# A change to a kernel

A Trainium2 kernel in raw Bass. Each change is traced through the code before it is run; then its result is given, and at the end why.

## The inputs

From the reference program:

~~~python
D_MODEL = 1024
BATCH = 1
SEQ = 2048
DEPTH = 1
CHUNK = 64
N_META = 16
PAD_FRONT = CHUNK - N_META
NORM_EPS = 1e-6
ROPE_THETA = 10000.0
NEG_INF = -1e30
ATT_HEADS = 8
ATT_KV_HEADS = 2
ATT_GROUP = ATT_HEADS // ATT_KV_HEADS
ATT_HEAD_DIM = 64
ATT_WIDTH = ATT_HEADS * ATT_HEAD_DIM
WINDOW = 128
WINDOW_CHUNKS = WINDOW // CHUNK
GLA_HEADS = 4
GLA_DK = 64
GLA_DV = 128
GLA_WIDTH = GLA_HEADS * GLA_DV
GLA_KEY_WIDTH = GLA_HEADS * GLA_DK
GLA_GATE_RANK = 16
GLA_GATE_TAU = 16.0
MIX_WIDTH = ATT_WIDTH + GLA_WIDTH
FFN_HIDDEN = ((8 * D_MODEL + 3 * 256 - 1) // (3 * 256)) * 256
ATT_KV_WIDTH = ATT_KV_HEADS * ATT_HEAD_DIM
IN_PROJ_WIDTH = SPLIT_POINTS[-1] + GLA_GATE_RANK
kernel_name = "hymba_gla_swa_sink_hybrid"
_drawn_inputs = setup_inputs
def setup_inputs(seed: int = 0) -> dict:
    key = jax.random.key(seed)
    ks = jax.random.split(key, 16)
    f32 = jnp.float32
    def nrm(k, shape, scale):
        return jax.random.normal(k, shape, f32) * scale
    def gain(k, shape):
        return 1.0 + 0.02 * jax.random.normal(k, shape, f32)
    return {
        "x": nrm(ks[0], (BATCH, SEQ, D_MODEL), 1.0),
        "meta_tokens": nrm(ks[1], (N_META, D_MODEL), 1.0),
        "mix_norm_g": gain(ks[2], (DEPTH, D_MODEL)),
        "w_in": nrm(ks[3], (DEPTH, D_MODEL, IN_PROJ_WIDTH), D_MODEL ** -0.5),
        "w_gla_gate": nrm(ks[4], (DEPTH, GLA_GATE_RANK, GLA_KEY_WIDTH), GLA_GATE_RANK ** -0.5),
        "b_gla_gate": nrm(ks[5], (DEPTH, GLA_KEY_WIDTH), 0.1),
        "attn_sinks": nrm(ks[6], (DEPTH, ATT_HEADS), 0.5),
        "attn_out_norm_g": gain(ks[7], (DEPTH, ATT_WIDTH)),
        "gla_out_norm_g": gain(ks[8], (DEPTH, GLA_WIDTH)),
        "w_out": nrm(ks[9], (DEPTH, MIX_WIDTH, D_MODEL), MIX_WIDTH ** -0.5),
        "ffn_norm_g": gain(ks[10], (DEPTH, D_MODEL)),
        "w_ffn_gate": nrm(ks[11], (DEPTH, D_MODEL, FFN_HIDDEN), D_MODEL ** -0.5),
        "w_ffn_up": nrm(ks[12], (DEPTH, D_MODEL, FFN_HIDDEN), D_MODEL ** -0.5),
        "w_ffn_down": nrm(ks[13], (DEPTH, FFN_HIDDEN, D_MODEL), FFN_HIDDEN ** -0.5),
        "final_norm_g": gain(ks[14], (D_MODEL,)),
    }
def setup_inputs(seed=0):
    import zlib
    import numpy as np
    out = dict(_drawn_inputs(seed))
    spreads = {}
    factors = {'b_gla_gate': 3.369,
     'attn_sinks': 8.0,
     'attn_out_norm_g': 4.836,
     'gla_out_norm_g': 8.0,
     'ffn_norm_g': 4.841,
     'final_norm_g': 2.868}
    for name, (base, spread) in spreads.items():
        noise = np.random.default_rng([zlib.crc32(name.encode()), seed]).standard_normal(out[name].shape)
        drawn = base * np.exp(spread * noise) if base else spread * noise
        out[name] = __import__('jax').numpy.asarray(drawn.astype(out[name].dtype))
    for name, factor in factors.items():
        out[name] = (out[name] * factor).astype(out[name].dtype)
    return out
~~~

## The kernel

This version passes the check below. Parts that the changes do not touch are left out, as marked.

~~~python
from contextlib import ExitStack
import concourse.bass as bass
from concourse import mybir
F32 = mybir.dt.float32
F32R = mybir.dt.float32r
ALU = mybir.AluOpType
ACT = mybir.ActivationFunctionType
AX = mybir.AxisListType
P = 128
D = 1024
KT = D // P
SEQ = 2048
CHUNK = 64
META = 16
TILES = SEQ // P
EPS = 1e-6
MASKED = -1e30
HEADS, KV_HEADS, HD = 8, 2, 64
GLA_HEADS, DK, DV, RANK = 4, 64, 128, 16
QK_SCALE = HD ** -0.5
HIDDEN = 2816
HT = HIDDEN // P
Z, K, V, Q, R = range(5)
WIDTH = [GLA_HEADS * DK + RANK, 2 * KV_HEADS * HD + GLA_HEADS * DK, GLA_HEADS * DV, HEADS * HD, GLA_HEADS * DV]
START = [sum(WIDTH[:g]) for g in range(5)]
ORDER = [Z, K, Q, V, R]
W_ORDER = [Z, K, V, Q, R]
STAGE = 7
KEYS = 2 * CHUNK + CHUNK + META
PREV, MKEY = 2 * CHUNK, 3 * CHUNK
KEYS2 = KEYS - P
BLK = 512
BLOCKS = SEQ // BLK
RING = 4
DOWN_PARTS = [8, 8, HT - 16]
UNITS_GU = 2 * HT
UNITS_DOWN = 3 * KT
UNITS = KT + UNITS_GU + UNITS_DOWN
AHEAD = 2
FIRST_DOWN = KT + UNITS_GU
def n_ev(g, n):
    return n + 2 if g in (Z, K, V) else n + 1
def phase_a(nc, sbuf, psum, sem, dram):
    (x_tok, x_tiles, meta_tok, meta_feat, w_in, g_in, w_gate, sinks, consts, rope, rope_meta, mixed) = dram
# ... lines 45 to 52 left out
    kv = [sbuf(f"kv{i}", [P, 512], F32) for i in range(2)]
    vg = sbuf("vg", [P, 512], F32)
    q = sbuf("q", [P, 512], F32)
    rg = sbuf("rg", [P, 512], F32)
    qz = sbuf("qz", [P, WIDTH[Z]], F32)
    mz = sbuf("mz", [META, RANK], F32)
# ... lines 59 to 68 left out
    stage = [work[:, 512 * i:512 * i + 512] for i in range(STAGE)]
# ... lines 70 to 87 left out
    stat = sbuf("stat", [P, 96], F32)
    x_ss, x_v, x_y, x_w, r_x = stat[:, 0:2], stat[:, 2:3], stat[:, 3:4], stat[:, 4:5], stat[:, 6:8]
# ... lines 90 to 92 left out
    proj = [psum(f"proj{i}", [P, 512], F32) for i in range(2)]
    t_a = psum("t_a", [P, 512], F32)
    t_b = psum("t_b", [P, 512], F32)
    gla = psum("gla", [P, 512], F32)
    pair = [psum(f"pair{i}", [P, 512], F32) for i in range(2)]
    att = psum("att", [P, 512], F32)
    stage_in = [sem(f"stage_in{i}") for i in range(STAGE)]
    cst_in, gain_in = sem("cst_in"), sem("gain_in")
    x_in, half_in, rot_in = sem("x_in"), sem("half_in"), sem("rot_in")
    init = sem("init")
    w_hi_ok, w_lo_ok = sem("w_hi_ok"), sem("w_lo_ok")
    half_sq, x_hi_ok, x_lo_ok = sem("half_sq"), sem("x_hi_ok"), sem("x_lo_ok")
    x_sum, x_v_ok, x_ln, x_y_ok, x_newton = sem("x_sum"), sem("x_v_ok"), sem("x_ln"), sem("x_y_ok"), sem("x_newton")
    mm = [sem(f"mm{g}") for g in range(5)]
    ev = [sem(f"ev{g}") for g in range(5)]
# ... lines 108 to 115 left out
    ds_mm, st_ok = sem("ds_mm"), sem("st_ok")
    pt_mm, pt_a, pt_b, pv_mm, o_mm = sem("pt_mm"), sem("pt_a"), sem("pt_b"), sem("pv_mm"), sem("o_mm")
    rc_ok, sg_exp, sg_ln, sg_ok, silu_ok = sem("rc_ok"), sem("sg_exp"), sem("sg_ln"), sem("sg_ok"), sem("silu_ok")
    o_sq, att_ok, att_sq, m_v_ok, m_ln, m_y_ok, m_newton = (
        sem(n) for n in ("o_sq", "att_ok", "att_sq", "m_v_ok", "m_ln", "m_y_ok", "m_newton"))
    mix_ok, mt_mm, mt_a, mt_b, mixed_out = sem("mix_ok"), sem("mt_mm"), sem("mt_a"), sem("mt_b"), sem("mixed_out")
    def sync(sp):
        def load_x(i, tile):
            rows = META if tile is None else P
            for h in range(2):
                if not (isinstance(i, int) and i == 0 and h == 0):
                    sp.wait_ge(half_sq, i * 2 + h)
                src = meta_tok[:, 512 * h:512 * h + 512] if tile is None else x_tok[
                    bass.ts(tile, P), 512 * h:512 * h + 512]
                sp.dma_start(x_half[0:rows, :], src).then_inc(half_in, 16)
                if h == 0:
                    if not (isinstance(i, int) and i == 0):
                        sp.wait_ge(x_lo_ok, i)
                    if tile is None:
                        sp.dma_start(x_raw[:, 0:KT * META], meta_feat).then_inc(x_in, 16)
                    else:
                        sp.dma_start(x_raw[:, :], x_tiles[bass.ds(tile, 1)].rearrange("t p k -> p (t k)")).then_inc(x_in, 16)
        sp.dma_start(gains[:, :], g_in).then_inc(gain_in, 16)
        load_x(0, None)
        sp.dma_start(cst[:, :], consts).then_inc(cst_in, 16)
        sp.dma_start(gate_w[:, :], w_gate).then_inc(cst_in, 16)
        sp.dma_start(snk[:, :], sinks).then_inc(cst_in, 16)
        sp.dma_start(rot_m[:, :], rope_meta).then_inc(cst_in, 16)
        sp.dma_start(rot[:, :], rope[0]).then_inc(rot_in, 16)
        load_x(1, 0)
        sp.wait_ge(w_lo_ok, 2 * KT)
        load_x(2, 1)
        sp.wait_ge(rq, 6)
        sp.dma_start(rot[:, :], rope[1]).then_inc(rot_in, 16)
        load_x(3, 2)
        def slot(t, has_rot, has_x):
            if has_rot:
                sp.wait_ge(rq, (t + 2) * 6)
                sp.dma_start(rot[:, :], rope[bass.ds(t + 2, 1)].rearrange("t p c -> p (t c)")).then_inc(rot_in, 16)
            if has_x:
                load_x(t + 4, t + 3)
        with sp.Fori(0, TILES - 4) as t:
            slot(t, True, True)
        for t in range(TILES - 4, TILES - 2):
            slot(t, True, t + 3 < TILES)
    def gpsimd(pool, ahead, later):
        for i, (g, k) in enumerate((g, k) for g in W_ORDER for k in range(KT)):
            if i >= STAGE:
                pool.wait_ge(w_lo_ok, i - STAGE + 1)
            pool.dma_start(stage[i % STAGE][:, 0:WIDTH[g]],
                           w_in[k * P:k * P + P, START[g]:START[g] + WIDTH[g]]).then_inc(stage_in[i % STAGE], 16)
        def store(t):
            pool.wait_ge(mt_a, t + 1)
            pool.wait_ge(mt_b, t + 1)
            pool.dma_start(mixed[:, :, bass.ts(t, P)].rearrange("f p c -> p f c"), pt).then_inc(mixed_out, 16)
        with pool.Fori(0, TILES - 2) as t:
            store(t)
        ahead()
        store(TILES - 2)
        later()
        store(TILES - 1)
        pool.wait_ge(mixed_out, 16 * TILES)
    def scalar(act, ahead_1, ahead_2, out_step):
        act.preload_act_table_set("natural_log_exp_and_others")
        def prep_a(i, par, rows=P, first=False):
            n = KT * rows
            act.wait_ge(half_in, i * 32 + 16)
            act.activation(x_half[0:rows, :], x_half[0:rows, :], ACT.Square,
                           accum_out=x_ss[0:rows, 0:1]).then_inc(half_sq, 1)
            act.wait_ge(x_in, i * 16 + 16)
            act.activation(x_hi[par][:, 0:n], x_raw[:, 0:n], ACT.Copy).then_inc(x_hi_ok, 1)
        def prep_b(i, rows=P):
            act.wait_ge(half_in, i * 32 + 32)
            act.activation(x_half[0:rows, :], x_half[0:rows, :], ACT.Square,
                           accum_out=x_ss[0:rows, 1:2]).then_inc(half_sq, 1)
        def prep_c(i, rows=P):
            act.wait_ge(x_v_ok, i + 1)
            act.activation(x_y[0:rows, :], x_v[0:rows, :], ACT.Ln).then_inc(x_ln, 1)
            act.wait_ge(x_ln, i + 1)
            act.activation(x_y[0:rows, :], x_y[0:rows, :], ACT.Exp, scale=-0.5).then_inc(x_y_ok, 1)
        def evac(g, n, bank, out):
            act.wait_ge(mm[g], n_ev(g, n))
            act.activation(out, proj[bank][:, 0:WIDTH[g]], ACT.Copy, scale=out_scale(n)).then_inc(ev[g], 1)
        par_of = {}
        def out_scale(n):
            return r_x[:, par_of["p"]:par_of["p"] + 1]
        def split_w(g):
            i0 = W_ORDER.index(g) * KT
            for k in range(KT):
                i = i0 + k
                act.wait_ge(stage_in[i % STAGE], 16 * (i // STAGE + 1))
                act.activation(w_hi[g][:, k, :], stage[i % STAGE][:, 0:WIDTH[g]],
                               ACT.Copy, scale=gains[:, k:k + 1]).then_inc(w_hi_ok, 1)
        act.wait_ge(gain_in, 16)
        prep_a(0, 1, META)
        prep_b(0, META)
        split_w(Z)
        prep_c(0, META)
        prep_a(1, 0)
        split_w(K)
        prep_b(1)
        prep_c(1)
        act.wait_ge(x_newton, 3)
        act.wait_ge(mm[Z], 1)
        act.activation(mz[:, :], proj[1][0:META, 256:272], ACT.Copy, scale=r_x[0:META, 1:2]).then_inc(ev[Z], 1)
        act.wait_ge(x_newton, 6)
        par_of["p"] = 0
        evac(Z, 0, 0, qz[:, :])
        act.wait_ge(mm[K], 1)
        act.activation(kv[1][0:META, :], proj[1][0:META, :], ACT.Copy, scale=r_x[0:META, 1:2]).then_inc(ev[K], 1)
        split_w(V)
        evac(K, 0, 0, kv[0][:, :])
        act.wait_ge(mm[V], 1)
        act.activation(rg[0:META, :], proj[1][0:META, :], ACT.Copy, scale=r_x[0:META, 1:2]).then_inc(ev[V], 1)
        split_w(Q)
        evac(Q, 0, 0, q[:, :])
        act.wait_ge(m_pe, 2)
        act.activation(la[0:META, :], gla[0:META, 0:256], ACT.Copy).then_inc(m_act, 1)
        act.activation(u[0:META, :], gla[0:META, 0:256], ACT.Abs).then_inc(m_act, 1)
        act.wait_ge(m_act, 2)
        act.activation(u[0:META, :], u[0:META, :], ACT.Exp, scale=-1.0).then_inc(m_act, 1)
        act.wait_ge(m_act, 3)
        act.activation(u[0:META, :], u[0:META, :], ACT.Ln, bias=1.0).then_inc(m_act, 1)
# ... lines 239 to 242 left out
        act.wait_ge(mm[V], 1)
        act.wait_ge(x_newton, 6)
        prep_a(2, 1)
        prep_b(2)
# ... lines 247 to 249 left out
        def queries(t):
            act.wait_ge(tq_mm, t + 1)
            act.activation(q_t[:, :, :], t_b[:, :].rearrange("p (h q) -> p h q", h=4), ACT.Copy,
                           scale=QK_SCALE).then_inc(q_t_ok, 1)
        queries(0)
        def slot(t, p, has_next, has_prep):
# ... lines 256 to 259 left out
            act.wait_ge(rc_ok, t + 1)
            act.activation(mix_gla, mix_gla, ACT.Exp, scale=-1.0).then_inc(sg_exp, 1)
            act.wait_ge(sg_exp, t + 1)
            act.activation(mix_gla, mix_gla, ACT.Ln, bias=1.0).then_inc(sg_ln, 1)
            if has_next:
                act.wait_ge(x_newton, (n + 2) * 3)
                act.wait_ge(ta_mm, t + 1)
                evac(Z, n, bank[0], qz[:, :])
            act.wait_ge(gate_mm, t + 1)
            act.activation(la[:, :], gla[:, 0:256], ACT.Copy).then_inc(l_ok, 1)
            act.activation(u[:, :], gla[:, 0:256], ACT.Abs).then_inc(abs_ok, 1)
            act.wait_ge(abs_ok, t + 1)
            act.activation(u[:, :], u[:, :], ACT.Exp, scale=-1.0).then_inc(exp_ok, 1)
            act.wait_ge(exp_ok, t + 1)
            act.activation(u[:, :], u[:, :], ACT.Ln, bias=1.0).then_inc(ln_ok, 1)
            act.wait_ge(sg_ln, t + 1)
            act.activation(mix_gla, mix_gla, ACT.Exp, scale=-1.0).then_inc(sg_ok, 1)
            def softmax(half):
                act.wait_ge(neg_ok, t * 2 + half + 1)
                for i in range(4):
                    c = 4 * half + i
                    e = act.activation(s[half][:, i, :], s[half][:, i, :], ACT.Exp, bias=neg_m[:, c:c + 1],
                                       accum_out=sums[:, c:c + 1])
                e.then_inc(p_ok, 1)
# ... lines 284 to 299 left out
            if not (isinstance(t, int) and t == 0):
                act.wait_ge(mixed_out, t * 16)
            act.activation(pt[:, 0:4, :], t_a[:, :].rearrange("p (h q) -> p h q", h=4), ACT.Copy).then_inc(pt_a, 1)
            if has_prep:
                act.wait_ge(mm[R], t + 1)
# ... lines 305 to 312 left out
            act.wait_ge(pt_mm, t * 2 + 2)
            act.activation(pt[:, 0:4, :], t_a[:, :].rearrange("p (h q) -> p h q", h=4), ACT.Copy).then_inc(pt_a, 1)
            if has_prep:
                prep_b(t + 3)
# ... lines 317 to 326 left out
            act.wait_ge(m_ln, t + 1)
            act.activation(m_y, m_y, ACT.Exp, scale=-0.5).then_inc(m_y_ok, 1)
            if has_prep:
                prep_c(t + 3)
# ... lines 331 to 337 left out
            act.wait_ge(mt_mm, t + 1)
            act.activation(pt[:, 0:4, :], t_a[:, :].rearrange("p (h q) -> p h q", h=4), ACT.Copy).then_inc(mt_a, 1)
            if has_next and not has_prep:
                ahead_2()
# ... lines 342 to 348 left out
    def vector(dve, ahead_1, ahead_2, out_step):
        def newton(v, y, w, out, done, base):
            dve.tensor_tensor(w, y, y, ALU.mult).then_inc(done, 1)
            dve.wait_ge(done, base + 1)
            dve.scalar_tensor_tensor(out=w, in0=w, scalar=-0.5, in1=v, op0=ALU.mult, op1=ALU.mult).then_inc(done, 1)
            dve.wait_ge(done, base + 2)
            dve.scalar_tensor_tensor(out=out, in0=w, scalar=1.5, in1=y, op0=ALU.add, op1=ALU.mult).then_inc(done, 1)
        def prep_lo(i, par, rows=P):
            n = KT * rows
            dve.wait_ge(x_hi_ok, i + 1)
            dve.tensor_tensor(x_lo[par][:, 0:n], x_raw[:, 0:n], x_hi[par][:, 0:n].bitcast(F32),
                              ALU.subtract).then_inc(x_lo_ok, 1)
        def prep_v(i, rows=P):
            dve.wait_ge(half_sq, i * 2 + 2)
            dve.tensor_tensor(x_w[0:rows, :], x_ss[0:rows, 0:1], x_ss[0:rows, 1:2], ALU.add).then_inc(x_sum, 1)
            dve.wait_ge(x_sum, i + 1)
            dve.tensor_scalar(x_v[0:rows, :], x_w[0:rows, :], 1.0 / D, EPS, ALU.mult, ALU.add).then_inc(x_v_ok, 1)
        def prep_r(i, par, rows=P):
            dve.wait_ge(x_y_ok, i + 1)
            newton(x_v[0:rows, :], x_y[0:rows, :], x_w[0:rows, :], r_x[0:rows, par:par + 1], x_newton, i * 3)
        def split_w(g):
            i0 = W_ORDER.index(g) * KT
            for k in range(KT):
                i = i0 + k
                dve.wait_ge(w_hi_ok, i + 1)
                dve.scalar_tensor_tensor(out=w_lo[g][:, k, :], in0=stage[i % STAGE][:, 0:WIDTH[g]],
                                         scalar=gains[:, k:k + 1], in1=w_hi[g][:, k, :].bitcast(F32),
                                         op0=ALU.mult, op1=ALU.subtract).then_inc(w_lo_ok, 1)
        def rotate(x, heads, table, done, base):
            rows = x.shape[0]
            xv = x.rearrange("p (h e d) -> p h e d", h=heads, e=2)
            tv = tmp[0:rows, 0:heads * HD].rearrange("p (h e d) -> p h e d", h=heads, e=2)
            half = HD // 2
            def tab(j, shape):
                tt = table[0:rows, half * j:half * j + half]
                for _ in range(len(shape) - 2):
                    tt = tt.unsqueeze(1)
                return tt.broadcast_to(shape)
            dve.tensor_tensor(tv[:, :, 0, :], xv[:, :, 1, :], tab(1, [rows, heads, half]), ALU.mult)
            dve.tensor_tensor(tv[:, :, 1, :], xv[:, :, 0, :], tab(2, [rows, heads, half]), ALU.mult).then_inc(done, 1)
            dve.wait_ge(done, base + 1)
            dve.tensor_tensor(xv, xv, tab(0, [rows, heads, 2, half]), ALU.mult).then_inc(done, 1)
            dve.wait_ge(done, base + 2)
            dve.tensor_tensor(x, x, tmp[0:rows, 0:heads * HD], ALU.add).then_inc(done, 1)
        dve.memset(z_t[:, :], 1.0).then_inc(init, 1)
        dve.memset(mask[:, :], 0.0).then_inc(init, 1)
        dve.memset(k_t[0][:, PREV:MKEY], 0.0).then_inc(init, 1)
        dve.memset(v_2[0][0:CHUNK, :], 0.0).then_inc(init, 1)
        dve.wait_ge(init, 2)
        dve.memset(mask[0:CHUNK, CHUNK:MKEY], MASKED).then_inc(init, 1)
        dve.memset(mask[CHUNK:P, PREV:MKEY], MASKED).then_inc(init, 1)
        dve.wait_ge(cst_in, 64)
        dve.tensor_scalar(nsnk[:, :], snk[:, :], -1.0, None, ALU.mult).then_inc(init, 1)
        dve.wait_ge(gain_in, 16)
        prep_lo(0, 1, META)
        prep_v(0, META)
        split_w(Z)
        prep_r(0, 1, META)
        prep_lo(1, 0)
        split_w(K)
        prep_v(1)
        prep_r(1, 0)
        dve.wait_ge(ev[K], 1)
        rotate(kv[1][0:META, 0:KV_HEADS * HD], KV_HEADS, rot_m, m_dve, 0)
        for i in range(2):
            dve.tensor_copy(v_2[i][CHUNK:CHUNK + META, :], kv[1][0:META, 128:256]).then_inc(m_dve, 1)
        split_w(V)
        dve.wait_ge(m_pe, 1)
        for i in range(2):
            dve.tensor_copy(k_t[i][:, MKEY:KEYS], t_a[:, 0:META]).then_inc(m_dve, 1)
        dve.tensor_copy(z_t[0:RANK, 0:META], t_a[0:RANK, META:2 * META]).then_inc(m_dve, 1)
        dve.wait_ge(ev[K], 2)
        dve.wait_ge(rot_in, 16)
        rotate(kv[0][:, 0:KV_HEADS * HD], KV_HEADS, rot, rk, 0)
        split_w(Q)
        dve.wait_ge(m_act, 4)
        dve.scalar_tensor_tensor(out=la[0:META, :], in0=la[0:META, :], scalar=0.0, in1=u[0:META, :],
                                 op0=ALU.min, op1=ALU.subtract).then_inc(m_dve, 1)
        dve.wait_ge(ev[Q], 1)
        dve.wait_ge(rk, 3)
        rotate(q[:, 0:256], 4, rot, rq, 0)
# ... lines 430 to 432 left out
        dve.wait_ge(m_act, 5)
        dve.tensor_tensor(u[0:META, :], kv[1][0:META, 256:512], u[0:META, :], ALU.mult).then_inc(m_dve, 1)
        dve.wait_ge(m_pe, 4)
        dve.tensor_copy(state[1][:, :, :], pair[1][:, 0:256].rearrange("p (g v) -> p g v", g=2)).then_inc(st_ok, 1)
        prep_lo(2, 1)
        prep_v(2)
        prep_r(2, 1)
        def turned(t, p):
            dve.wait_ge(ta_mm, t + 1)
            dve.tensor_copy(z_t[0:RANK, :], t_a[0:RANK, 0:P]).then_inc(z_t_ok, 1)
            dve.tensor_copy(k_t[p][:, 0:P], t_a[:, 384:512])
            dve.tensor_copy(k_t[1 - p][:, PREV:MKEY], t_a[:, 384 + CHUNK:512])
            dve.tensor_scalar(qg_t[:, :, :], t_a[:, 128:384].rearrange("p (g q) -> p g q", g=2), DK ** -0.5, None,
                              ALU.mult).then_inc(k_t_ok, 1)
        turned(0, 0)
        def slot(t, p, has_next, has_prep):
            pn = 1 - p
            n = t + 1
            dve.wait_ge(ev[R], t + 1)
            if not (isinstance(t, int) and t == 0):
                dve.wait_ge(mt_mm, t)
            dve.tensor_scalar(mix_gla, rg[:, :], -80.0, None, ALU.max).then_inc(rc_ok, 1)
            def scores(half):
                dve.wait_ge(sc_mm, t * 2 + half + 1)
# ... lines 457 to 472 left out
            dve.wait_ge(sg_ok, t + 1)
            dve.tensor_tensor(rg[:, :], rg[:, :], mix_gla, ALU.mult).then_inc(silu_ok, 1)
            dve.tensor_copy(v_2[pn][0:CHUNK, :], kv[p][CHUNK:P, 128:256]).then_inc(v2_ok, 1)
            if not has_next:
                out_step(0)
# ... lines 478 to 480 left out
            dve.wait_ge(dec_ok, t * 2 + 2)
            dve.tensor_tensor(u[:, :], kv[p][:, 256:512], u[:, :], ALU.mult).then_inc(kdec_ok, 1)
            dve.memset(mask[0:CHUNK, PREV:MKEY], 0.0)
            if has_next:
                dve.wait_ge(ev[K], n_ev(K, n))
                dve.wait_ge(rot_in, (t + 2) * 16)
                rotate(kv[pn][:, 0:KV_HEADS * HD], KV_HEADS, rot, rk, n * 3)
# ... lines 488 to 504 left out
            if has_next:
                dve.wait_ge(ev[Q], n_ev(Q, n))
                dve.wait_ge(rk, (n + 1) * 3)
                rotate(q[:, 0:256], 4, rot, rq, n * 6)
# ... lines 509 to 556 left out
        with dve.Fori(1, TILES // 2 - 1) as i:
            slot(i * 2, 0, True, True)
            slot(i * 2 + 1, 1, True, True)
        slot(TILES - 2, 0, True, False)
        slot(TILES - 1, 1, False, False)
    def tensor(pe, out_tile):
        def project(g, par, bank, ks=range(KT), rows=P, weights_at=None):
            out = proj[bank][0:rows, 0:WIDTH[g]]
            for k in ks:
                if weights_at is not None:
                    pe.wait_ge(w_lo_ok, weights_at + k + 1)
                f = slice(k * rows, k * rows + rows)
                pe.matmul(out, x_hi[par][:, f], w_hi[g][:, k, :], start=k == 0, stop=False)
                pe.matmul(out, x_lo[par][:, f], w_hi[g][:, k, :], start=False, stop=False)
                e = pe.matmul(out, x_hi[par][:, f], w_lo[g][:, k, :], start=False, stop=k == KT - 1)
            if ks[-1] == KT - 1:
                e.then_inc(mm[g], 1)
        def at(g):
            return W_ORDER.index(g) * KT
        pe.wait_ge(x_lo_ok, 1)
        project(Z, 1, 1, rows=META, weights_at=at(Z))
        pe.wait_ge(x_lo_ok, 2)
        project(Z, 0, 0, weights_at=at(Z))
        pe.wait_ge(ev[Z], 1)
        project(K, 1, 1, rows=META, weights_at=at(K))
        pe.wait_ge(ev[Z], 2)
        project(K, 0, 0, weights_at=at(K))
        pe.wait_ge(ev[K], 1)
        project(V, 1, 1, rows=META, weights_at=at(V))
        pe.wait_ge(m_dve, 3)
        pe.wait_ge(cst_in, 64)
        pe.transpose(t_a[:, 0:META], kv[1][0:META, 0:P], ident[0:META, 0:META])
        pe.transpose(t_a[0:RANK, META:2 * META], mz[:, :], ident[0:META, 0:META]).then_inc(m_pe, 1)
        pe.wait_ge(ev[K], 2)
        project(Q, 0, 0, weights_at=at(Q))
        pe.wait_ge(m_dve, 8)
        pe.matmul(gla[0:META, 0:256], z_t[0:RANK + 1, 0:META], gate_w[:, :], start=True, stop=True).then_inc(m_pe, 1)
        pe.wait_ge(ev[V], 1)
        project(V, 0, 1, weights_at=at(V))
        pe.wait_ge(m_dve, 9)
        pe.matmul(gla[0:META, 0:256], later[0:META, 0:META], la[0:META, :], start=True, stop=True).then_inc(m_pe, 1)
        pe.wait_ge(ev[Q], 1)
        project(R, 0, 0, weights_at=at(R))
        pe.wait_ge(m_dve, 10)
        for h in range(GLA_HEADS):
            r = slice(h % 2 * DK, h % 2 * DK + DK)
            e = pe.matmul(pair[1][r, h // 2 * DV:h // 2 * DV + DV], u[0:META, h * DK:h * DK + DK],
                          rg[0:META, h * DV:h * DV + DV], start=True, stop=True)
        e.then_inc(m_pe, 1)
        def turn(t, p):
            pe.wait_ge(ev[Z], n_ev(Z, t))
            pe.transpose(t_a[0:RANK, 0:P], qz[:, 256:272], ident)
            for g in range(2):
                pe.transpose(t_a[:, P + g * P:2 * P + g * P], qz[:, g * P:g * P + P], ident)
            pe.wait_ge(rk, (t + 1) * 3)
            pe.transpose(t_a[:, 384:512], kv[p][:, 0:P], ident).then_inc(ta_mm, 1)
            pe.wait_ge(rq, (t + 1) * 6)
            for j in range(4):
                e = pe.transpose(t_b[:, j * P:j * P + P], q[:, j * P:j * P + P], ident)
            e.then_inc(tq_mm, 1)
        pe.wait_ge(m_dve, 8)
        turn(0, 0)
        def slot(t, p, has_next):
# ... lines 620 to 623 left out
            if not has_next:
                pe.wait_ge(ev[V], n_ev(V, t))
                out_tile(0)
            if has_next:
                pe.wait_ge(x_lo_ok, n + 2)
                pe.wait_ge(ev[V], n_ev(V, t))
                project(Z, pn, bank[0])
            pe.wait_ge(z_t_ok, t + 1)
            pe.matmul(gla[:, 0:256], z_t[0:RANK + 1, :], gate_w[:, :], start=True, stop=True).then_inc(gate_mm, 1)
            def scores(half):
                for b in range(2):
                    r = slice(b * HD, b * HD + HD)
                    for j in range(2):
                        e = pe.matmul(pair[b][:, j * KEYS:j * KEYS + KEYS], q_t[r, 2 * half + j, :],
                                      k_t[p][r, :], start=True, stop=True)
                e.then_inc(sc_mm, 1)
# ... lines 640 to 645 left out
            scores(0)
            pe.wait_ge(ev[R], n_ev(R, t))
            if has_next:
                project(K, pn, bank[1])
# ... lines 650 to 658 left out
            if has_next:
                pe.wait_ge(ev[Z], n_ev(Z, n))
                project(Q, pn, bank[2])
            else:
# ... lines 663 to 688 left out
            if has_next:
                pe.wait_ge(ev[K], n_ev(K, n))
                project(V, pn, bank[3])
            else:
                out_tile(3)
            def attend(half):
                pe.wait_ge(pt_a, t * 2 + half + 1)
                pe.wait_ge(pt_b, t * 2 + half + 1)
                for i in range(4):
                    kvh = i // 2
                    c = 4 * half + i
                    d = slice(kvh * HD, kvh * HD + HD)
                    dv = slice(P + kvh * HD, P + kvh * HD + HD)
                    out = att[:, c * HD:c * HD + HD]
                    pe.matmul(out, pt[:, i, :], kv[p][:, dv], start=True, stop=False)
                    e = pe.matmul(out, pt[0:KEYS2, 4 + i, :], v_2[p][0:KEYS2, d], start=False, stop=True)
                e.then_inc(pv_mm, 1)
# ... lines 706 to 718 left out
            if has_next:
                pe.wait_ge(ev[Q], n_ev(Q, n))
                project(R, pn, bank[4], range(1))
            else:
# ... lines 723 to 745 left out
def phase_b(nc, sbuf, psum, sem, dram, done_a):
# ... lines 747 to 779 left out
    OUT_BANKS = [ps_o[0], ps_o[1], ps_u[1], ps_g[1]]
    raw_in = [sem(f"raw_in{i}") for i in range(RING)]
    w_hi_ok, w_lo_ok, w_used = sem("bw_hi_ok"), sem("bw_lo_ok"), sem("bw_used")
    gain_in, const_ok = sem("bgain_in"), sem("bconst_ok")
# ... lines 784 to 796 left out
    def is0(v):
        return isinstance(v, int) and v == 0
    def out_bank(b, m):
        return (ps_o[m % 2] if is0(b) else OUT_BANKS[m % 4])[:, :]
    def over_blocks(eng, body):
        body(0, True, False)
        with eng.Fori(1, BLOCKS - 1) as b:
            body(b, False, False)
        body(BLOCKS - 1, False, True)
    def sync(sp):
        sp.wait_ge(mm[K], n_ev(K, TILES - 1))
        sp.dma_start(gm[:, :], g_mix).then_inc(gain_in, 16)
        sp.dma_start(gf[:, :], g_ffn).then_inc(gain_in, 16)
        sp.dma_start(go[:, :], g_out).then_inc(gain_in, 16)
        def load(n, unit, slot, tiles=KT, free=True):
            if free:
                sp.wait_ge(w_lo_ok, n - (RING - 1))
            sp.dma_start(raw[slot][:, 0:tiles * P],
                         stream[bass.ds(unit, 1)].rearrange("u p c -> p (u c)")[:, 0:tiles * P]).then_inc(raw_in[slot], 16)
        for i in range(RING):
            load(i, i, i, free=False)
        def rest(b, start):
            n0 = b * UNITS
            with sp.Fori(start, FIRST_DOWN // RING) as i:
                for j in range(RING):
                    load(n0 + i * RING + j, i * RING + j, j)
            with sp.Fori(0, UNITS_DOWN // 12) as i:
                for j in range(12):
                    load(n0 + FIRST_DOWN + i * 12 + j, i * 12 + (FIRST_DOWN + j), j % RING, DOWN_PARTS[j % 3])
        rest(0, 1)
        with sp.Fori(1, BLOCKS) as b:
            rest(b, 0)
        for m in range(1, KT, 2):
            sp.wait_ge(y_ok, (BLOCKS - 1) * KT + m + 1)
            sp.dma_start(out[m, :, bass.ts(BLOCKS - 1, BLK)], h[:, m, :]).then_inc(y_last, 16)
        sp.wait_ge(y_last, 16 * (KT // 2))
    def gpsimd(pool):
        def load_mix(b, m):
            pool.dma_start(mix_in[m % 4][:, :], mixed[m, :, bass.ts(b, BLK)]).then_inc(mix_ld[m % 4], 16)
        def load_x(b, m):
            pool.dma_start(x_in[m % 2][:, :], x_feat[m, :, bass.ts(b, BLK)]).then_inc(x_ld[m % 2], 16)
        def store_y(b, m):
            pool.wait_ge(y_ok, b * KT + m + 1)
            pool.dma_start(out[m, :, bass.ts(b, BLK)], h[:, m, :]).then_inc(y_out[m], 16)
        def ahead():
            pool.wait_ge(mixed_out, BLK // P * 16)
            pool.wait_ge(mm[K], n_ev(K, TILES - 1))
            for m in range(4):
                load_mix(0, m)
            for m in range(2):
                load_x(0, m)
            for m in range(4, KT):
                pool.wait_ge(mu_lo, m - 3)
                load_mix(0, m)
        def later():
            for m in range(2, KT):
                pool.wait_ge(h_mid, m - 1)
                load_x(0, m)
        def body(b, first, last):
            if not first:
                for m in range(2):
                    pool.wait_ge(h_mid, b * KT - 1 + m)
                    load_x(b, m)
                store_y(b - 1, 0)
                for m in range(KT):
                    if m + 1 < KT:
                        store_y(b - 1, m + 1)
                    if m + 2 < KT:
                        pool.wait_ge(h_mid, b * KT + m + 1)
                        load_x(b, m + 2)
            if not last:
                for m in range(KT):
                    pool.wait_ge(mu_lo, b * KT + (m + 5))
                    load_mix(b + 1, m)
        def blocks():
            over_blocks(pool, body)
            for m in range(0, KT, 2):
                store_y(BLOCKS - 1, m)
            for m in range(KT):
                pool.wait_ge(y_out[m], 16 * (BLOCKS - m % 2))
        return ahead, later, blocks
    def scalar(act):
        def split(n, slot, tiles=KT, free=True):
            act.wait_ge(raw_in[slot], n_in(n, slot))
            if free:
                act.wait_ge(w_used, n - (RING - 1))
            act.activation(wh[slot][:, 0:tiles * P], raw[slot][:, 0:tiles * P], ACT.Copy).then_inc(w_hi_ok, 1)
        def n_in(n, slot):
            return (n - slot) * (16 // RING) + 16
        def split_mix(b, m):
            act.wait_ge(mix_ld[m % 4], b * 32 + (m // 4 + 1) * 16)
            act.activation(u_hi[:, m, :], mix_in[m % 4][:, :], ACT.Copy, scale=gm[:, m:m + 1]).then_inc(mu_hi, 1)
        def root(i):
            act.wait_ge(sum_mm, i + 1)
            act.activation(rms[:, :], ps_s[:, :], ACT.Sqrt, bias=eps[:, :], scale=1.0 / D).then_inc(root_ok, 1)
        def square(b, m, i, ready, before, done):
            act.wait_ge(ready, b * KT + m + 1)
            if m == 0 and not is0(i):
                act.wait_ge(sum_mm, i)
            if m >= 2:
                act.wait_ge(before, b * KT + m)
            act.activation(acc[:, :] if m == 0 else sq[:, :], h[:, m, :], ACT.Square).then_inc(done, 1)
        def ahead_1():
            act.wait_ge(gain_in, 48)
            act.wait_ge(const_ok, 2)
            act.wait_ge(mm[Q], n_ev(Q, TILES - 1))
            split(0, 0, free=False)
            for m in range(4):
                split_mix(0, m)
        def ahead_2():
            for m in range(4, KT):
                split_mix(0, m)
            split(1, 1, free=False)
            act.wait_ge(mm[V], n_ev(V, TILES - 1))
            split_both(0, False)
        def split_both(b, free=True):
            for n in range(AHEAD, RING):
                split(b * UNITS + n, n, free=free)
        def out_step(b, m):
            n = m + RING
            if n < KT + AHEAD:
                split(b * UNITS + n, n % RING)
            square(b, m, b * 2, h_mid, acc_mid, sq_mid)
# ... lines 920 to 934 left out
            def gu(j, n, slot0, norm=None):
                split(n + 2, (slot0 + 2) % RING)
                split(n + 3, (slot0 + 3) % RING)
                if norm is not None:
                    root(norm)
                    if first:
                        act.wait_ge(mixed_out, TILES * 16)
                jj = b * HT + j
                act.wait_ge(g_ok, jj + 1)
                act.activation(gate[:, :], gate[:, :], ACT.Silu).then_inc(silu_ok, 1)
                act.wait_ge(prod_ok, jj + 1)
                act.activation(a_hi[:, bass.ds(j, 1), :].rearrange("p a c -> p (a c)"), up[:, :], ACT.Copy).then_inc(a_hi_ok, 1)
# ... lines 947 to 965 left out
        def blocks():
            over_blocks(act, body)
            root(BLOCKS * 2 - 1)
        return ahead_1, ahead_2, out_step, blocks
    def vector(dve):
        def split(n, slot, tiles=KT):
            dve.wait_ge(w_hi_ok, n + 1)
            c = slice(0, tiles * P)
            dve.tensor_tensor(wl[slot][:, c], raw[slot][:, c], wh[slot][:, c].bitcast(F32),
                              ALU.subtract).then_inc(w_lo_ok, 1)
        def split_mix(b, m):
            dve.wait_ge(mu_hi, b * KT + m + 1)
            dve.scalar_tensor_tensor(out=u_lo[:, m, :], in0=mix_in[m % 4][:, :], scalar=gm[:, m:m + 1],
                                     in1=u_hi[:, m, :].bitcast(F32), op0=ALU.mult, op1=ALU.subtract).then_inc(mu_lo, 1)
        def invert(i):
            dve.wait_ge(root_ok, i + 1)
            dve.reciprocal(rms[:, :], rms[:, :]).then_inc(rms_ok, 1)
            dve.wait_ge(rms_ok, i + 1)
        def accumulate(b, m, squared, done):
            dve.wait_ge(squared, b * KT + m + 1)
            if m == 0:
                return
            if m > 1:
                dve.wait_ge(done, b * KT + m)
            dve.tensor_tensor(acc[:, :], acc[:, :], sq[:, :], ALU.add).then_inc(done, 1 if m > 1 else 2)
        def finish(b, m):
            dve.scalar_tensor_tensor(out=h[:, m, :], in0=h[:, m, :], scalar=go[:, m:m + 1], in1=rms[:, :],
                                     op0=ALU.mult, op1=ALU.mult).then_inc(y_ok, 1)
        def ahead_1():
            dve.wait_ge(mm[K], n_ev(K, TILES - 1))
            dve.memset(ones[:, :], 1.0).then_inc(const_ok, 1)
            dve.memset(eps[:, :], EPS).then_inc(const_ok, 1)
            dve.wait_ge(gain_in, 48)
            dve.wait_ge(mm[Q], n_ev(Q, TILES - 1))
            split(0, 0)
            for m in range(4):
                split_mix(0, m)
        def ahead_2():
            for m in range(4, KT):
                split_mix(0, m)
            split(1, 1)
            dve.wait_ge(mm[V], n_ev(V, TILES - 1))
            split_both(0)
        def split_both(b):
            for n in range(AHEAD, RING):
                split(b * UNITS + n, n)
        def out_step(b, m):
            if m:
                accumulate(b, m - 1, sq_mid, acc_mid)
            if not is0(b):
                dve.wait_ge(y_out[m], b * 16)
            dve.wait_ge(w_used, b * UNITS + (m + 1))
            dve.wait_ge(x_ld[m % 2], b * 64 + (m // 2 + 1) * 16)
            dve.tensor_tensor(h[:, m, :], out_bank(b, m), x_in[m % 2][:, :], ALU.add).then_inc(h_mid, 1)
            n = m + RING
            if n < KT + AHEAD:
                split(b * UNITS + n, n % RING)
        def body(b, first, last):
            n0 = b * UNITS
            def residual_lo(k):
                dve.wait_ge(u_hi_ok, b * KT + k + 1)
                dve.scalar_tensor_tensor(out=u_lo[:, k, :], in0=h[:, k, :], scalar=gf[:, k:k + 1],
                                         in1=u_hi[:, k, :].bitcast(F32), op0=ALU.mult,
                                         op1=ALU.subtract).then_inc(u_lo_ok, 1)
# ... lines 1030 to 1077 left out
        def blocks():
            over_blocks(dve, body)
            invert(BLOCKS * 2 - 1)
            for m in range(KT):
                finish(BLOCKS - 1, m)
# ... lines 1083 to 1097 left out
        def sum_squares(accumulated, value, i):
            pe.wait_ge(accumulated, value)
            if not is0(i):
                pe.wait_ge(root_ok, i)
            if is0(i):
                pe.wait_ge(const_ok, 2)
            pe.matmul(ps_s[:, :], ones[:, :], acc[:, :], start=True, stop=True).then_inc(sum_mm, 1)
        def out_tile(b, m):
            if is0(b):
                if m >= 2:
                    pe.wait_ge(h_mid, m - 1)
            elif m >= 4:
                pe.wait_ge(h_mid, b * KT + m - 3)
            elif m < 2:
                pe.wait_ge(h_end, b * KT - 1 + m)
            else:
                pe.wait_ge(up_ok, b * HT)
            unit(out_bank(b, m), b * UNITS + m, m % RING, u_hi, u_lo, KT, ready=(mu_lo, b * KT),
                 used=mix_used if m == KT - 1 else None)
# ... lines 1117 to 1124 left out
            def gu(j, par, n, slot0, ready):
                if not (first and isinstance(j, int) and j < 2):
                    pe.wait_ge(up_ok, b * HT + j - 1)
                unit(ps_g[par][:, :], n, slot0, u_hi, u_lo, KT, ready=ready)
                if ready is not None:
                    sum_squares(acc_mid, b * KT + KT, b * 2)
                unit(ps_u[par][:, :], n + 1, slot0 + 1, u_hi, u_lo, KT)
# ... lines 1132 to 1149 left out
        def blocks():
            over_blocks(pe, body)
            sum_squares(acc_end, BLOCKS * KT, BLOCKS * 2 - 1)
        return out_tile, blocks
    return sync, gpsimd, scalar, vector, tensor
def build(nc, *dram):
    (x_tok, x_tiles, x_feat, meta_tok, meta_feat, w_in, g_in, w_gate, sinks, consts, rope, rope_meta,
     stream, g_mix, g_ffn, g_out, out) = dram
    mixed = nc.dram_tensor("mixed", [KT, P, SEQ], F32, kind="Internal").ap()
    with ExitStack() as sems:
        def sem(name):
            return sems.enter_context(nc.semaphore(name))
        with ExitStack() as mem:
            *phase_a_engines, done_a = phase_a(nc, lambda *a: mem.enter_context(nc.sbuf_tensor(*a)),
                                               lambda *a: mem.enter_context(nc.psum_tensor(*a)), sem,
# ... lines 1165 to 1167 left out
        with ExitStack() as mem:
            sync_b, gpsimd_b, scalar_b, vector_b, tensor_b = phase_b(
                nc, lambda *a: mem.enter_context(nc.sbuf_tensor(*a)), lambda *a: mem.enter_context(nc.psum_tensor(*a)),
# ... lines 1171 to 1173 left out
                def _(sp):
                    sync_a(sp)
                    sync_b(sp)
                @block.gpsimd
                def _(pool):
                    ahead, later, blocks = gpsimd_b(pool)
                    gpsimd_a(pool, ahead, later)
                    blocks()
                @block.scalar
                def _(act):
                    ahead_1, ahead_2, out_step, blocks = scalar_b(act)
                    scalar_a(act, ahead_1, ahead_2, lambda m: out_step(0, m))
                    blocks()
                @block.vector
                def _(dve):
                    ahead_1, ahead_2, out_step, blocks = vector_b(dve)
                    vector_a(dve, ahead_1, ahead_2, lambda m: out_step(0, m))
                    blocks()
                @block.tensor
                def _(pe):
                    out_tile, blocks = tensor_b(pe)
                    tensor_a(pe, lambda m: out_tile(0, m))
                    blocks()
def layouts(x, meta_tokens, mix_norm_g, w_in, w_gla_gate, b_gla_gate, attn_sinks, attn_out_norm_g, gla_out_norm_g,
            w_out, ffn_norm_g, w_ffn_gate, w_ffn_up, w_ffn_down, final_norm_g):
    import numpy as np
    def cols(start, count):
        return np.arange(start, start + count)
# ... lines 1202 to 1210 left out
    rows = np.concatenate([att_rows, a + np.arange(vw)])
    def per_partition(v):
        return np.ascontiguousarray(v.reshape(KT, P).T)
    def units(w):
        k = w.shape[0] // P
        w = w.reshape(k, P, -1, P).transpose(2, 1, 0, 3)
        parts, at = [], 0
        for n in ([KT] if k == KT else DOWN_PARTS):
            part = np.zeros((w.shape[0], P, KT, P), w.dtype)
            part[:, :, :n] = w[:, :, at:at + n]
            parts.append(part)
            at += n
        return np.stack(parts, 1).reshape(-1, P, KT * P)
# ... lines 1224 to 1234 left out
    return {
# ... lines 1236 to 1243 left out
        "sinks": np.tile(attn_sinks[0][heads], (P, 1)),
# ... lines 1245 to 1252 left out
def kernel(**inputs):
    import numpy as np
    import concourse.bacc as bacc
    from concourse.bass_utils import run_bass_kernel_spmd
    nc = bacc.Bacc("TRN2", target_bir_lowering=False, num_devices=1)
    arrays = {k: np.ascontiguousarray(v) for k, v in layouts(**{k: np.asarray(v) for k, v in inputs.items()}).items()}
    args = [nc.dram_tensor(k, v.shape, mybir.dt.from_np(v.dtype), kind="ExternalInput").ap() for k, v in arrays.items()]
    args.append(nc.dram_tensor("out", [KT, P, SEQ], F32, kind="ExternalOutput").ap())
    build(nc, *args)
    r = run_bass_kernel_spmd(nc, [arrays], core_ids=[0])
    got = r.results[0]["out"]
    return np.ascontiguousarray(got.reshape(D, SEQ).T)[None]
~~~

## The check

Each version is built for the chip and then run in the instruction-level simulator with its race detector on. The run must end, and the outputs must be finite and agree with the reference within bounds. A version can fail by a data race, a semaphore race, a deadlock, NaN or inf, wrong values, a read of memory that it has not written, or a refusal by the build. The simulator fills memory that was never written with NaN and refuses most reads of bytes that still belong to an earlier tile.

## Change 1, to the kernel above

~~~diff
--- before.py
+++ after.py
@@ -26,6 +26,7 @@
 ORDER = [Z, K, Q, V, R]
 W_ORDER = [Z, K, V, Q, R]
 STAGE = 7
+SP_SLOTS = (4, 5, 6)
 KEYS = 2 * CHUNK + CHUNK + META
 PREV, MKEY = 2 * CHUNK, 3 * CHUNK
 KEYS2 = KEYS - P
@@ -96,6 +97,7 @@
     gla = psum("gla", [P, 512], F32)
     pair = [psum(f"pair{i}", [P, 512], F32) for i in range(2)]
     att = psum("att", [P, 512], F32)
+    meta_bank = {Z: pair[0], K: pair[1], V: att}
     stage_in = [sem(f"stage_in{i}") for i in range(STAGE)]
     cst_in, gain_in = sem("cst_in"), sem("gain_in")
     x_in, half_in, rot_in = sem("x_in"), sem("half_in"), sem("rot_in")
@@ -119,6 +121,14 @@
     o_sq, att_ok, att_sq, m_v_ok, m_ln, m_y_ok, m_newton = (
         sem(n) for n in ("o_sq", "att_ok", "att_sq", "m_v_ok", "m_ln", "m_y_ok", "m_newton"))
     mix_ok, mt_mm, mt_a, mt_b, mixed_out = sem("mix_ok"), sem("mt_mm"), sem("mt_a"), sem("mt_b"), sem("mixed_out")
+    def load_weights(queue, mine, pieces):
+        for i in pieces:
+            g, k = W_ORDER[i // KT], i % KT
+            if i % STAGE in mine:
+                if i >= STAGE:
+                    queue.wait_ge(w_lo_ok, i - STAGE + 1)
+                queue.dma_start(stage[i % STAGE][:, 0:WIDTH[g]],
+                                w_in[k * P:k * P + P, START[g]:START[g] + WIDTH[g]]).then_inc(stage_in[i % STAGE], 16)
     def sync(sp):
         def load_x(i, tile):
             rows = META if tile is None else P
@@ -137,14 +147,16 @@
                         sp.dma_start(x_raw[:, :], x_tiles[bass.ds(tile, 1)].rearrange("t p k -> p (t k)")).then_inc(x_in, 16)
         sp.dma_start(gains[:, :], g_in).then_inc(gain_in, 16)
         load_x(0, None)
+        load_weights(sp, SP_SLOTS, range(STAGE))
+        load_x(1, 0)
         sp.dma_start(cst[:, :], consts).then_inc(cst_in, 16)
         sp.dma_start(gate_w[:, :], w_gate).then_inc(cst_in, 16)
         sp.dma_start(snk[:, :], sinks).then_inc(cst_in, 16)
         sp.dma_start(rot_m[:, :], rope_meta).then_inc(cst_in, 16)
         sp.dma_start(rot[:, :], rope[0]).then_inc(rot_in, 16)
-        load_x(1, 0)
-        sp.wait_ge(w_lo_ok, 2 * KT)
+        load_weights(sp, SP_SLOTS, range(STAGE, 3 * KT))
         load_x(2, 1)
+        load_weights(sp, SP_SLOTS, range(3 * KT, 5 * KT))
         sp.wait_ge(rq, 6)
         sp.dma_start(rot[:, :], rope[1]).then_inc(rot_in, 16)
         load_x(3, 2)
@@ -159,11 +171,7 @@
         for t in range(TILES - 4, TILES - 2):
             slot(t, True, t + 3 < TILES)
     def gpsimd(pool, ahead, later):
-        for i, (g, k) in enumerate((g, k) for g in W_ORDER for k in range(KT)):
-            if i >= STAGE:
-                pool.wait_ge(w_lo_ok, i - STAGE + 1)
-            pool.dma_start(stage[i % STAGE][:, 0:WIDTH[g]],
-                           w_in[k * P:k * P + P, START[g]:START[g] + WIDTH[g]]).then_inc(stage_in[i % STAGE], 16)
+        load_weights(pool, [i for i in range(STAGE) if i not in SP_SLOTS], range(5 * KT))
         def store(t):
             pool.wait_ge(mt_a, t + 1)
             pool.wait_ge(mt_b, t + 1)
@@ -199,34 +207,36 @@
         par_of = {}
         def out_scale(n):
             return r_x[:, par_of["p"]:par_of["p"] + 1]
-        def split_w(g):
+        def split_w(g, ks=range(KT)):
             i0 = W_ORDER.index(g) * KT
-            for k in range(KT):
+            for k in ks:
                 i = i0 + k
                 act.wait_ge(stage_in[i % STAGE], 16 * (i // STAGE + 1))
                 act.activation(w_hi[g][:, k, :], stage[i % STAGE][:, 0:WIDTH[g]],
                                ACT.Copy, scale=gains[:, k:k + 1]).then_inc(w_hi_ok, 1)
         act.wait_ge(gain_in, 16)
         prep_a(0, 1, META)
+        split_w(Z)
         prep_b(0, META)
-        split_w(Z)
         prep_c(0, META)
         prep_a(1, 0)
-        split_w(K)
+        split_w(K, range(4))
         prep_b(1)
         prep_c(1)
         act.wait_ge(x_newton, 3)
         act.wait_ge(mm[Z], 1)
-        act.activation(mz[:, :], proj[1][0:META, 256:272], ACT.Copy, scale=r_x[0:META, 1:2]).then_inc(ev[Z], 1)
+        act.activation(mz[:, :], meta_bank[Z][0:META, 256:272], ACT.Copy, scale=r_x[0:META, 1:2]).then_inc(ev[Z], 1)
+        split_w(K, range(4, KT))
         act.wait_ge(x_newton, 6)
         par_of["p"] = 0
         evac(Z, 0, 0, qz[:, :])
+        split_w(V, range(4))
         act.wait_ge(mm[K], 1)
-        act.activation(kv[1][0:META, :], proj[1][0:META, :], ACT.Copy, scale=r_x[0:META, 1:2]).then_inc(ev[K], 1)
-        split_w(V)
-        evac(K, 0, 0, kv[0][:, :])
+        act.activation(kv[1][0:META, :], meta_bank[K][0:META, :], ACT.Copy, scale=r_x[0:META, 1:2]).then_inc(ev[K], 1)
+        evac(K, 0, 1, kv[0][:, :])
+        split_w(V, range(4, KT))
         act.wait_ge(mm[V], 1)
-        act.activation(rg[0:META, :], proj[1][0:META, :], ACT.Copy, scale=r_x[0:META, 1:2]).then_inc(ev[V], 1)
+        act.activation(rg[0:META, :], meta_bank[V][0:META, :], ACT.Copy, scale=r_x[0:META, 1:2]).then_inc(ev[V], 1)
         split_w(Q)
         evac(Q, 0, 0, q[:, :])
         act.wait_ge(m_pe, 2)
@@ -366,9 +376,9 @@
         def prep_r(i, par, rows=P):
             dve.wait_ge(x_y_ok, i + 1)
             newton(x_v[0:rows, :], x_y[0:rows, :], x_w[0:rows, :], r_x[0:rows, par:par + 1], x_newton, i * 3)
-        def split_w(g):
+        def split_w(g, ks=range(KT)):
             i0 = W_ORDER.index(g) * KT
-            for k in range(KT):
+            for k in ks:
                 i = i0 + k
                 dve.wait_ge(w_hi_ok, i + 1)
                 dve.scalar_tensor_tensor(out=w_lo[g][:, k, :], in0=stage[i % STAGE][:, 0:WIDTH[g]],
@@ -397,22 +407,24 @@
         dve.wait_ge(init, 2)
         dve.memset(mask[0:CHUNK, CHUNK:MKEY], MASKED).then_inc(init, 1)
         dve.memset(mask[CHUNK:P, PREV:MKEY], MASKED).then_inc(init, 1)
+        dve.wait_ge(gain_in, 16)
+        prep_lo(0, 1, META)
+        split_w(Z)
+        prep_v(0, META)
+        prep_r(0, 1, META)
+        prep_lo(1, 0)
+        split_w(K, range(4))
+        prep_v(1)
+        prep_r(1, 0)
+        split_w(K, range(4, KT))
         dve.wait_ge(cst_in, 64)
         dve.tensor_scalar(nsnk[:, :], snk[:, :], -1.0, None, ALU.mult).then_inc(init, 1)
-        dve.wait_ge(gain_in, 16)
-        prep_lo(0, 1, META)
-        prep_v(0, META)
-        split_w(Z)
-        prep_r(0, 1, META)
-        prep_lo(1, 0)
-        split_w(K)
-        prep_v(1)
-        prep_r(1, 0)
+        split_w(V, range(4))
         dve.wait_ge(ev[K], 1)
         rotate(kv[1][0:META, 0:KV_HEADS * HD], KV_HEADS, rot_m, m_dve, 0)
         for i in range(2):
             dve.tensor_copy(v_2[i][CHUNK:CHUNK + META, :], kv[1][0:META, 128:256]).then_inc(m_dve, 1)
-        split_w(V)
+        split_w(V, range(4, KT))
         dve.wait_ge(m_pe, 1)
         for i in range(2):
             dve.tensor_copy(k_t[i][:, MKEY:KEYS], t_a[:, 0:META]).then_inc(m_dve, 1)
@@ -560,8 +572,8 @@
         slot(TILES - 2, 0, True, False)
         slot(TILES - 1, 1, False, False)
     def tensor(pe, out_tile):
-        def project(g, par, bank, ks=range(KT), rows=P, weights_at=None):
-            out = proj[bank][0:rows, 0:WIDTH[g]]
+        def project(g, par, bank, ks=range(KT), rows=P, weights_at=None, into=None):
+            out = (into or proj[bank])[0:rows, 0:WIDTH[g]]
             for k in ks:
                 if weights_at is not None:
                     pe.wait_ge(w_lo_ok, weights_at + k + 1)
@@ -574,30 +586,28 @@
         def at(g):
             return W_ORDER.index(g) * KT
         pe.wait_ge(x_lo_ok, 1)
-        project(Z, 1, 1, rows=META, weights_at=at(Z))
+        project(Z, 1, None, rows=META, weights_at=at(Z), into=meta_bank[Z])
         pe.wait_ge(x_lo_ok, 2)
         project(Z, 0, 0, weights_at=at(Z))
-        pe.wait_ge(ev[Z], 1)
-        project(K, 1, 1, rows=META, weights_at=at(K))
-        pe.wait_ge(ev[Z], 2)
-        project(K, 0, 0, weights_at=at(K))
-        pe.wait_ge(ev[K], 1)
-        project(V, 1, 1, rows=META, weights_at=at(V))
+        project(K, 1, None, rows=META, weights_at=at(K), into=meta_bank[K])
+        project(K, 0, 1, weights_at=at(K))
+        project(V, 1, None, rows=META, weights_at=at(V), into=meta_bank[V])
         pe.wait_ge(m_dve, 3)
         pe.wait_ge(cst_in, 64)
         pe.transpose(t_a[:, 0:META], kv[1][0:META, 0:P], ident[0:META, 0:META])
         pe.transpose(t_a[0:RANK, META:2 * META], mz[:, :], ident[0:META, 0:META]).then_inc(m_pe, 1)
-        pe.wait_ge(ev[K], 2)
+        pe.wait_ge(ev[Z], 2)
         project(Q, 0, 0, weights_at=at(Q))
         pe.wait_ge(m_dve, 8)
         pe.matmul(gla[0:META, 0:256], z_t[0:RANK + 1, 0:META], gate_w[:, :], start=True, stop=True).then_inc(m_pe, 1)
-        pe.wait_ge(ev[V], 1)
+        pe.wait_ge(ev[K], 2)
         project(V, 0, 1, weights_at=at(V))
         pe.wait_ge(m_dve, 9)
         pe.matmul(gla[0:META, 0:256], later[0:META, 0:META], la[0:META, :], start=True, stop=True).then_inc(m_pe, 1)
         pe.wait_ge(ev[Q], 1)
         project(R, 0, 0, weights_at=at(R))
         pe.wait_ge(m_dve, 10)
+        pe.wait_ge(ev[V], 1)
         for h in range(GLA_HEADS):
             r = slice(h % 2 * DK, h % 2 * DK + DK)
             e = pe.matmul(pair[1][r, h // 2 * DV:h // 2 * DV + DV], u[0:META, h * DK:h * DK + DK],
~~~

### Trace

1. Hunks in order.
   - `SP_SLOTS = (4, 5, 6)`: names three of the seven staging slots.
   - `meta_bank`: the META projections of Z, K, V move to PSUM `pair[0]`, `pair[1]`, `att`.
   - `load_weights`: weight pieces 0..39 are divided between SP and Pool by `i % STAGE`; touches `stage`, `stage_in`, `w_lo_ok`.
   - `sync`: weight loads are placed around `load_x(1, 0)`, the constants and `load_x(2, 1)`; `wait_ge(w_lo_ok, 2 * KT)` goes.
   - `gpsimd`: Pool loads only slots 0..3.
   - `scalar`: `split_w` takes `ks`; `prep_b(0)` moves behind `split_w(Z)`; K and V are split in halves; evacuations read the new banks, and K tile 0 reads `proj[1]`.
   - `vector`: the same reordering; the `cst_in` wait and `nsnk` move later.
   - `tensor`: `project` gains `into`; several `ev` waits move or go.

2. Slot ownership. Could two queues feed one `stage_in` semaphore? The test `i % STAGE in mine` gives slots 4, 5, 6 to SP and 0..3 to Pool, so each semaphore has one issuing queue. A reload waits `w_lo_ok >= i - STAGE + 1`, meaning piece i-7 has been consumed by DVE, which itself waited on `w_hi_ok` for ScalarE's read. Each slot therefore has one load in flight, as the Trainium skill's DMA page requires for a shared count of 16. Closed.

3. First trips on SP. `load_x(0, None)`: the h=1 half waits `half_sq >= 1`, given by `prep_a(0, 1, META)`, which is first on ScalarE after `gain_in`. Pieces 4, 5, 6 are then issued with no wait. `load_x(1, 0)`: h=0 waits `half_sq >= 2`, given by `prep_b(0, META)`, now behind `split_w(Z)`. That split needs pieces 0..7; 4..6 are already issued, and 7 sits in slot 0 on Pool with `w_lo_ok >= 1`. No cycle. Next `x_lo_ok >= 1` comes from `prep_lo(0)`, and h=1 waits `half_sq >= 3`, from `prep_a(1, 0)`, whose needs (`half_in` 48, `x_in` 32) are issued before that wait. Closed.

4. Middle trips on SP: `range(STAGE, 3 * KT)` is 7..23, of which SP owns 11, 12, 13, 18, 19, 20, with waits `w_lo_ok` 5, 6, 7, 12, 13, 14. ScalarE reaches piece 11 in `split_w(K, range(4))`, after `prep_a(1, 0)`; SP is past `load_x(1, 0)` by then. Pieces 12..15 follow `prep_c(1)`, `x_newton` 3 and `mm[Z]` 1. The META Z projection needs `w_lo_ok` 8 only. V pieces 18..20 are issued before `load_x(2, 1)`. So Z, K and V all arrive.

5. `load_x(2, 1)` on SP. With i=2 the waits are, in order: h=0 `half_sq >= 4`; then `x_lo_ok >= 2`; then h=1 `half_sq >= 5`. The increments are one per `prep_a` and one per `prep_b`: `prep_a(0)` 1, `prep_b(0)` 2, `prep_a(1)` 3, `prep_b(1)` 4, `prep_a(2, 1)` 5. The value 4 arrives after `split_w(K, range(4))`. The value 5 needs ScalarE to reach `prep_a(2, 1)`.

6. Where does `prep_a(2, 1)` stand on ScalarE? The printed order is `split_w(V, range(4, KT))`, `wait_ge(mm[V], 1)`, the `rg` copy, `split_w(Q)`, `evac(Q, 0, 0, ...)`, the META gate activations, lines 239 to 242 left out, `wait_ge(mm[V], 1)`, `wait_ge(x_newton, 6)`, `prep_a(2, 1)`. Nothing is left out between the start of ScalarE's body work at `wait_ge(gain_in, 16)` and `split_w(Q)`. Thus `split_w(Q)` precedes the fifth `half_sq` increment.

7. Question: can `split_w(Q)` finish while SP is held at `half_sq >= 5`? Q is third in `W_ORDER` counting from 0, so its pieces are 24..31.
   - Piece 24: 24 % 7 = 3, on Pool; it arrives.
   - Piece 25: 25 % 7 = 4, on SP. ScalarE runs `act.wait_ge(stage_in[i % STAGE], 16 * (i // STAGE + 1))`, that is `stage_in[4] >= 64`.
   - Slot 4 gets pieces 4, 11, 18, 25, so 64 requires piece 25's own load; before it the count is 48.
   - Piece 25 is issued by `load_weights(sp, SP_SLOTS, range(3 * KT, 5 * KT))`, which follows `load_x(2, 1)` in SP's stream.
   - Pool's call covers the same range but skips slots 4..6, so no other queue loads piece 25.
   
   SP waits for `half_sq` 5 from ScalarE, and ScalarE waits for `stage_in[4]` 64 from SP. Each instruction sits behind the other's wait in an in-order stream. This is a cycle on every schedule.

8. Does the earlier arrangement resolve this count? There, all weight pieces were on Pool, and SP's wait at `half_sq >= 5` held up no weights. SP alone stalled until ScalarE came round. The new placement after `load_x(2, 1)` is what creates the dependency.

9. Could something release it? DVE and PE do not raise `half_sq` in printed lines, and SP's own wait precedes the load. The missing 239–242 lie behind `split_w(Q)` on the same engine, so they cannot be reached. The cycle stands.

10. Remaining places, up to the stall. New banks: Z META is written to `pair[0]`, read after `mm[Z] >= 1`; PE is then on `proj[0]`, `pair[1]` and `proj[1]`, so no bank is shared with that read. K META sits in `pair[1]`, read after `mm[K] >= 1`; the next writer of `pair[1]` waits `m_dve` 10 and follows DVE work that waited `ev[K]` 1. V META in `att` is read after `mm[V] >= 1`. `proj[1]` for K tile 0 is overwritten by V only after `ev[K] >= 2`, and `proj[0]` by Q only after `ev[Z] >= 2`. All close.

11. `mz` lost its direct `ev[Z]` wait before the transpose. PE waits `m_dve` 3, which DVE raises after `ev[K] >= 1`, and the `mz` copy precedes that evacuation on ScalarE, a strict FIFO engine by the Trainium skill's PSUM page. Closed.

12. Statistics: `prep_a(1, 0)` rewrites `x_ss` after `prep_c(0)` waited `x_v_ok` 1, which follows DVE's sum. `prep_c(1)` waits `x_v_ok` 2, behind the first newton on DVE. `x_raw` for tile 0 waits `x_lo_ok` 1. Closed.

13. The dropped `w_lo_ok >= 16` before `load_x(2, 1)`: the printed readers of `x_half` and `x_raw` are covered by `half_sq` 4 and `x_lo_ok` 2. Where these two buffers are placed is in left-out lines, so no fault rests on that.

14. Weighing: the only fault found is the SP/ScalarE cycle at piece 25, certain on every schedule. The accesses executed before it are ordered by printed waits. The forecast is that the run stops with ScalarE at `stage_in[4] >= 64` and SP at `half_sq >= 5`, the other engines queuing up behind them.

Verdict before the run: it deadlocks (chance of passing: 2 in 100).

### Result

The version failed with a data race.

~~~text
RaceCondition: Single-core race (core 0)
WRITE(stat) without proper synchronization with prior op READ(stat) which is DVE instruction #20, but this WRITE is only synchronized with DVE instructions through #19.
Prior Instruction I-2517 : DVE TensorScalarPtr wait:S[x_newton]>=2 out=[dt.float32@stat_set+7:[[96, 16], [1, 1]]] in=[dt.float32@stat_set+4:[[96, 16], [1, 1]], 1.5, dt.float32@stat_set+3:[[96, 16], [1, 1]]] op0=AluOpType.add reverse0=False op1=AluOpType.mult reverse1=False apply_transpose=False is_tensor_scalar_addr=False is_scalar_tensor_tensor=True is_tensor_tensor_scan=False negate_second_output=False  update:S[x_newton]++1
Current Instruction I-2529 : DVE TensorTensor wait:S[half_sq]>=4 out=[dt.float32@stat_set+4:[[96, 128], [1, 1]]] in=[dt.float32@stat_set:[[96, 128], [1, 1]], dt.float32@stat_set+1:[[96, 128], [1, 1]]] op=AluOpType.add  update:S[x_sum]++1
~~~

## Trying a fix

The message names column 4 of `stat`, `x_w`. The prior read, DVE #20, is the last operation of `newton` in `prep_r(0, 1, META)`; the current write is `x_w` in `prep_v(1)`, which waits only `half_sq` 4. The prior operation's `x_newton` 2 covers #19, not itself. Formerly all of `split_w(K)` lay between: piece 15's load waits `w_lo_ok` 9, a DVE increment after `newton`. Now `split_w(K, range(4))` stops at piece 11, whose load waits 5, so nothing orders #20. Step 12 trusted queue order. A wait for `x_newton` 3 before the write supplies it and also orders `prep_c(1)`'s rewrite of `x_y`. Step 7's SP/ScalarE cycle remains real; SP must issue piece 25 before `load_x(2, 1)`. Likely R, too, is split before `prep_a(2, 1)`, so all weights go first.

~~~diff
--- before.py
+++ after.py
@@ -155,7 +155,6 @@
         sp.dma_start(rot_m[:, :], rope_meta).then_inc(cst_in, 16)
         sp.dma_start(rot[:, :], rope[0]).then_inc(rot_in, 16)
-        load_weights(sp, SP_SLOTS, range(STAGE, 3 * KT))
+        load_weights(sp, SP_SLOTS, range(STAGE, 5 * KT))
         load_x(2, 1)
-        load_weights(sp, SP_SLOTS, range(3 * KT, 5 * KT))
         sp.wait_ge(rq, 6)
         sp.dma_start(rot[:, :], rope[1]).then_inc(rot_in, 16)
@@ -415,4 +414,5 @@
         prep_lo(1, 0)
         split_w(K, range(4))
+        dve.wait_ge(x_newton, 3)
         prep_v(1)
         prep_r(1, 0)
~~~

`x_newton` reaches 3 when the META `newton` ends, earlier in the same queue, so the new wait orders the read and cannot block. With piece 25 no longer behind `half_sq` 5, ScalarE can finish `split_w(Q)`. SP's last piece, 39, waits `w_lo_ok` 33, one R piece consumed. Were R split after `prep_a(2, 1)` in the left-out ScalarE lines, a new cycle would stand; the split on DVE likely precedes `prep_lo(2, 1)`, which makes that improbable. Chance of passing: 85 in 100.

The patched version passed the check.

The run confirms the two hunks together, in the simulator only; the patched version was not run on a chip. Neither hunk was tested alone. Two points of the try need correction. Step 12 did not trust queue order for `x_w`; it never weighed that column. `prep_c(1)`'s rewrite of `x_y` was ordered without the new wait, since `x_v_ok` 2 is raised by a DVE instruction after #20. The try guessed that R is split before `prep_a(2, 1)`; the pass bears out at least piece 32, since piece 39 now precedes `load_x(2, 1)`. Given up: `load_x(2, 1)` no longer runs ahead of Q's and R's weights on SP, though its first half needed only `half_sq` 4.

## Why change 1 failed

Issue order on one engine does not order one compute instruction's rewrite after an earlier compute instruction's read for the check: the writer's queue must have run an explicit drain between the two, or have waited, directly or through another engine's waits, for an increment by the reader or by a later compute instruction of that engine. The message shows that issue order does not suffice. In the kernel before the change, ScalarE's wait for the last K piece carried that increment back to DVE.

On a chip this pair is likely harmless (not run): the skill gives VectorE a strict FIFO, and `prep_lo(1, 0)` plus four splits lie between read and write.

The trace in hindsight. Step 12 went wrong. Its sentences on `x_ss` and `prep_c(1)` needed a list of the accesses to the shared scratch `x_w` beside them, which DVE itself rewrites; it wrote "Closed" without one. Asking of `prep_v(1)` which increment after the first `newton` its `half_sq` wait depends on finds none. Step 14's "ordered by printed waits" is therefore false: the cycle is not the only fault, and its forecast of where the run stops was wrong.

Steps 5 to 7 hold. The run stopped at the race before it could show the cycle.

To carry over. When a loop between two uses of a scratch column is split or shortened, list every same-engine read and rewrite of that column and trace the writer's semaphore value back: the removed iterations may have carried the only ordering, through another engine and a load queue.
